# A change to a kernel

A Trainium2 kernel in Tile for eight cores. Each change is traced through the code before it is run; then its result is given, and at the end why.

## The inputs

From the reference program:

~~~python
D_MODEL = 2048
BATCH = 1
SEQ = 512
DEPTH = 1
CHUNK = 64
CONV_WIDTH = D_MODEL
CONV_K = 3
SSM_WIDTH = D_MODEL // 2
SSM_GROUP = 16
SSM_GROUPS = SSM_WIDTH // SSM_GROUP
SSM_STATE = 64
DT_MIN = 0.001
DT_MAX = 0.1
RMS_EPS = 1e-6
_SIZES = (CONV_WIDTH, CONV_WIDTH, CONV_WIDTH, CONV_WIDTH,
          SSM_WIDTH, SSM_WIDTH,
          D_MODEL, D_MODEL)
N_IN = int(sum(_SIZES))
SPLITS = tuple(int(s) for s in np.cumsum(_SIZES)[:-1])
D_MIX = D_MODEL
WIDTH_A = D_MIX // 2
WIDTH_B = D_MIX - WIDTH_A
CHUNK_2 = 128
HEADS_A = 8
DH_A = WIDTH_A // HEADS_A
HEADS_B = 16
DH_B = WIDTH_B // HEADS_B
Q_BLOCK = 128
EPS = 1e-6
SPLIT_SIZES = (WIDTH_A, WIDTH_A, WIDTH_A, WIDTH_B, WIDTH_B, WIDTH_B, WIDTH_B, HEADS_B)
D_IN = sum(SPLIT_SIZES)
_drawn_inputs = setup_float32
def setup_float32(seed=0):
    out = dict(first_inputs(seed))
    for name, value in second_inputs(seed + 1).items():
        if name != "x":
            out[name + "_2"] = value
    return out
def setup_float32(seed=0):
    import zlib
    import numpy as np
    out = dict(_drawn_inputs(seed))
    spreads = {}
    factors = {'norm_g': 5.152,
     'a_re': 64.0,
     'a_im': 64.0,
     'log_dt': 64.0,
     'b_re': 64.0,
     'b_im': 64.0,
     'c_re': 64.0,
     'c_im': 64.0,
     'b_glu': 200.0,
     'b_ada_2': 4.881,
     'ln_v_b_2': 8.0,
     'd_skip': 3.435,
     'w_glu': 4.84,
     'w_out_b': 2.993}
    for name, (base, spread) in spreads.items():
        noise = np.random.default_rng([zlib.crc32(name.encode()), seed]).standard_normal(out[name].shape)
        drawn = base * np.exp(spread * noise) if base else spread * noise
        out[name] = __import__('jax').numpy.asarray(drawn.astype(out[name].dtype))
    for name, factor in factors.items():
        out[name] = (out[name] * factor).astype(out[name].dtype)
    return out
def setup_inputs():
    return {k: jnp.asarray(v).astype(jnp.bfloat16) for k, v in setup_float32(0).items()}
~~~

## The kernel

This version passes the check below. Parts that the changes do not touch are left out, as marked.

~~~python
import math
import numpy as np
import concourse.bass as bass
from concourse import mybir
_AX = ("core_a", "core_b", "hbm")
def input_shard_spec():
    col3 = (None, None, _AX)
    grp = (None, _AX, None)
    return {
        "x": col3, "norm_g": (None, _AX),
        "conv_w": col3, "w_out_a": col3, "w_glu": col3, "w_out_b": col3, "w_o": col3, "w_out_2": col3,
        "a_re": grp, "a_im": grp, "log_dt": (None, _AX),
        "b_re": (None, _AX, None, None), "b_im": (None, _AX, None, None),
        "c_re": (None, _AX, None, None), "c_im": (None, _AX, None, None),
        "d_skip": grp, "b_glu": (None, _AX), "final_g": (_AX,),
        "norm_g_2": (None, _AX), "ln_v_g_2": (None, _AX), "ln_v_b_2": (None, _AX),
        "w_s_2": (None, _AX, None, None), "b_s_2": (None, _AX, None), "b_f_2": (None, _AX),
        "final_g_2": (_AX,),
    }
def kernel(tc, ins, outs):
    nc = tc.nc
    BF, F32 = mybir.dt.bfloat16, mybir.dt.float32
    A = mybir.AluOpType
    ACT = mybir.ActivationFunctionType
    X = mybir.AxisListType.X
    V, S, G, T, SY = nc.vector, nc.scalar, nc.gpsimd, nc.tensor, nc.sync
    out = outs[0]
    GRP = [list(range(8))]
    D, EPS, TWO_PI = 2048, 1e-6, 6.283184
    MAGIC = 12582912.0
# ... lines 31 to 46 left out
    with es:
# ... lines 48 to 52 left out
        paux = es.enter_context(tc.psum_pool(name="paux", bufs=3))
        ET = mybir.EngineType
        es.enter_context(tc.manual_schedule(engines={ET.PE, ET.DVE, ET.Activation, ET.SP, ET.Pool}))
        def acc(shape, dt=F32):
            return pacc.tile(shape, dt, name="acc", tag="acc")
        def aux(shape, dt=F32):
            return paux.tile(shape, dt, name="aux", tag="aux")
        def sb(shape, dt, name, tag=None, bufs=None):
            kw = {}
            if bufs:
                kw["bufs"] = bufs
            return ap_.tile(shape, dt, name=name, tag=tag or name, **kw)
        def table(name):
            S.preload_act_table_set(name)
        xs = sb([128, 4, 256], BF, "xs", tag="xq")
        SY.dma_start(out=xs[:], in_=ins["x"][0].rearrange("(k p) n -> p k n", p=128))
        cb = cp.tile([128, 448], BF, name="cb")
        S.dma_start(out=cb[:, 0:192], in_=cb_d[:, 0:192])
        gcb = cp.tile([128, 2], BF, name="gcb")
        S.dma_start(out=gcb[:], in_=ins["norm_g"][0].rearrange("(b p) -> p b", p=128))
        pid = SY.partition_id()
        def slab(i):
            return wp.tile([128, 16, 258 if i == 5 else 256], BF, name="w", tag="w%d" % i)
        def wcol(src, off, n):
            return src[0, :, bass.ds(pid * n + off, n)].rearrange("(k p) n -> p k n", p=128)
        def wfull(src):
            return src[0].rearrange("(k p) n -> p k n", p=128)
        w_v = slab(0)
        wv_src = ins["w_in"][0, :, bass.ds(pid * 256, 256)].rearrange("(r c p) n -> p r c n", c=2, p=128)
# ... lines 82 to 84 left out
        prow2 = cp.tile([8, 128], BF, name="prow2")
        SY.dma_start(out=prow2[0:4, :], in_=ins["a_re"][0].rearrange("(q a) p -> q (a p)", a=2))
        SY.dma_start(out=prow2[4:8, :], in_=ins["a_im"][0].rearrange("(q a) p -> q (a p)", a=2))
        ldt = cp.tile([4, 2], BF, name="ldt")
        SY.dma_start(out=ldt[:], in_=ins["log_dt"][0].rearrange("(q a) -> q a", a=2))
        prow = cp.tile([64, 128], BF, name="prow")
# ... lines 91 to 98 left out
        cf = cp.tile([128, 580], F32, name="cf")
        epst = cp.tile([128, 2], F32, name="epst")
        uf, blk16, glm, gpm = cf[:, 0:128], cf[:, 128:256], cf[:, 256:384], cf[:, 384:388]
        identf, iota = cf[:, 388:516], cf[:, 516:580]
        epsc = epst[:, 0:1]
        wz = sb([128, 512], BF, "wz", tag="rho")
        V.memset(wz[:], 0.0)
        V.memset(epst[:, 0:1], EPS)
# ... lines 107 to 109 left out
        def warm(n):
            for _ in range(n):
                T.matmul(p_wz[:], lhsT=wz[:, 0:128], rhs=wz[:], start=True, stop=True)
# ... lines 113 to 117 left out
        gcol = cp.tile([128, 2], F32, name="gcol")
# ... lines 119 to 121 left out
        hT = gp_.tile([128, 8, 2, 512], BF, name="hT", tag="gA")
        sxg = gp_.tile([128, 8, 4], F32, name="sxg")
        shg = gp_.tile([128, 8, 2], F32, name="shg")
        ybg = gp_.tile([128, 8, 512], BF, name="ybg")
        yag = gp_.tile([128, 8, 2, 512], BF, name="yag", tag="gB")
        yb2g = gp_.tile([128, 8, 512], BF, name="yb2g")
        def bc(cc, i, dst, src, pat):
            cc.remote_dma_broadcast_einops(dst, src, remote_sem=cc.sems[i], repeat=pat)
            cc.wait_inc(cc.sems[i], 16, acquire=[dst])
        _ctx = es.enter_context(contextlib.ExitStack())
        cc = _ctx.enter_context(tc.collective(replica_groups=GRP, shared_outs=[hT[:], sxg[:], shg[:], ybg[:], yag[:], yb2g[:]], sems=10))
        for c in range(2):
            p_x = aux([128, 4, 128], BF)
            for k in range(4):
                T.transpose(p_x[:, k], xs[:, k, 128 * c:128 * c + 128], identb)
            for hh in range(2):
                o = slice(256 * hh, 256 * hh + 256)
                V.tensor_scalar(hown[:, c, o], p_x[:, 2 * hh:2 * hh + 2].rearrange("p k t -> p (k t)"), gcol[:, c:c + 1], None, A.mult)
                bc(cc, 2 * c + hh, hT[:, :, c, o], hown[:, c, o], "R p t -> S p R t")
                if c + hh == 0:
                    V.tensor_copy(w_v[0:1, 9, 0:1], hown[0:1, 0, 0:1])
                    SY.dma_start(out=wv_dst[:, 4:8, 1], in_=wv_src[:, 4:8, 1])
                    SY.dma_start(out=cb[:, 192:448], in_=cb_d[:, 192:448])
                    bc(cc, 9, sxg[:], ssq[:], "R p k -> S p R k")
            S.copy(xot[:, c], p_x[:].rearrange("p k t -> p (k t)"))
        xotf = xot
        warm(7)
        bre = cp.tile([128, 4, 16], BF, name="bre")
        bim = cp.tile([128, 4, 16], BF, name="bim")
# ... lines 151 to 156 left out
        def gated_slab(i):
            t = slab(i)
            V.tensor_copy(t[0:1, 0, 0:1], hown[0:1, 1, 511:512])
            return t
        w_cg = gated_slab(1)
        for q in range(2):
# ... lines 163 to 171 left out
        cfb = cp.tile([128, 388], BF, name="cfb")
        SY.dma_start(out=cfb[:], in_=cf_d[:, :])
        cld = cp.tile([128, 2, 2, 64], BF, name="cld")
# ... lines 175 to 181 left out
        def load_ad(s):
            t = slab(0) if s == 2 else gated_slab((4, 6)[s])
            SY.dma_start(out=t[:, :, 0:256], in_=wcol(ins["w_ada_2"], 2048 * s, 256))
            w_ad.append(t)
# ... lines 186 to 194 left out
        bad_bc = cp.tile([128, 256], BF, name="bad_bc")
        SY.dma_start(out=bad_bc[:], in_=ins["b_ada_2"][0, bass.ds(pid * 256 + 4096, 256)].unsqueeze(0).partition_broadcast(128))
        fg_bc = cp.tile([128, 256], BF, name="fg_bc")
        SY.dma_start(out=fg_bc[:], in_=ins["final_g"][:].unsqueeze(0).partition_broadcast(128))
        fg2_bc = cp.tile([128, 256], BF, name="fg2_bc")
        SY.dma_start(out=fg2_bc[:], in_=ins["final_g_2"][:].unsqueeze(0).partition_broadcast(128))
        lnb_bc = cp.tile([128, 128], BF, name="lnb_bc")
        SY.dma_start(out=lnb_bc[:], in_=ins["ln_v_b_2"][:, :].partition_broadcast(128))
        bf_bc = cp.tile([128, 2], BF, name="bf_bc")
        SY.dma_start(out=bf_bc[:], in_=ins["b_f_2"][:, :].partition_broadcast(128))
        wsl = cp.tile([128, 128], BF, name="wsl")
        SY.dma_start(out=wsl[:], in_=ins["w_s_2"][0, 0])
        bsr = cp.tile([1, 128], BF, name="bsr")
# ... lines 208 to 224 left out
        def load_late(src, which):
# ... lines 226 to 233 left out
            elif which == "g2":
                late["g2"] = slab(3)
                V.tensor_copy(late["g2"][0:1, 0, 0:1], src)
                for q in range(2):
                    SY.dma_start(out=late["g2"][:, 8 * q:8 * q + 8, 0:128], in_=wcol(ins["w_in_2"], 6144, 128)[:, 8 * q:8 * q + 8])
            else:
                late["w2"] = slab(4)
                V.tensor_copy(late["w2"][0:1, 0, 0:1], src)
                for q in range(2):
                    SY.dma_start(out=late["w2"][:, 8 * q:8 * q + 8, 0:256], in_=wfull(ins["w_out_2"])[:, 8 * q:8 * q + 8])
        def proj(w, coff):
            ps = acc([128, 512])
            for kt in range(16):
                T.matmul(ps[:], lhsT=w[:, kt, coff:coff + 128], rhs=hT[:, kt // 2, kt % 2, :], start=(kt == 0), stop=(kt == 15))
            return ps
        ps_v = [acc([128, 512]) for _ in range(2)]
        def v_piece(c, hh):
            o = slice(256 * hh, 256 * hh + 256)
            for b in range(2):
                for r in range(8):
                    T.matmul(ps_v[b][:, o], lhsT=w_v[:, 2 * r + c, 128 * b:128 * b + 128], rhs=hT[:, r, c, o],
                             start=(r + c + hh == 0), stop=(r + c == 8), skip_group_check=True)
# ... lines 256 to 260 left out
        ldrow = cp.tile([4, 2, 64], BF, name="ldrow")
        V.tensor_copy(ldrow[:], ldt[:].unsqueeze(2).to_broadcast([4, 2, 64]))
        pc = cp.tile([128, 8], F32, name="pc")
# ... lines 264 to 289 left out
        def turns(ap, scr):
            V.tensor_scalar(scr, ap, MAGIC, MAGIC, A.add, A.subtract)
            yield
            V.tensor_tensor(ap, ap, scr, A.subtract)
        def weave(*gens):
            gens = list(gens)
            while gens:
                for g in list(gens):
                    try:
                        next(g)
                    except StopIteration:
                        gens.remove(g)
# ... lines 302 to 322 left out
        def split2(dst, src):
            V.tensor_copy(dst[:, 0], src)
            V.tensor_tensor(dst[:, 1], src, dst[:, 0], A.subtract)
        def bcast_rows(ps, hl, n):
            for k in range(n):
                for w in range(2):
                    T.matmul(ps[:, 128 * k:128 * k + 128], lhsT=hl[:, w, k:k + 1].to_broadcast([128, 128]), rhs=identb,
                             start=(k + w == 0), stop=(w == 1), skip_group_check=True)
        def scales():
            V.tensor_copy(sxs[:, 0], sx[:])
            yield
            V.tensor_tensor(sxs[:, 1], sx[:], sxs[:, 0], A.subtract)
            yield
# ... lines 336 to 359 left out
        v_piece(1, 1)
        rho = sb([128, 4, 2, 64], F32, "rho")
        G.tensor_copy(rho[:].rearrange("p g r n -> p g (r n)"), mag[:, 8, :].unsqueeze(2).to_broadcast([128, 4, 128]))
        G.memset(rho[:, :, :, 0:1], 0.0)
        er = sb([128, 9, 4], F32, "er")
        ei = sb([128, 9, 4], F32, "ei")
# ... lines 366 to 382 left out
        V.tensor_tensor(qi[:], qi[:], den[:], A.mult)
        b4 = lambda t: t.unsqueeze(2).to_broadcast([128, 4, 16])
        brr = sb([128, 4, 16], F32, "brr")
        bri = sb([128, 4, 16], F32, "bri")
# ... lines 387 to 392 left out
        V.tensor_tensor(brr[:], brr[:], s64[:, 1], A.subtract)
        e8 = lambda t: t[:, 0:8, :].unsqueeze(3).to_broadcast([128, 8, 4, 16])
        b8 = lambda t: t[:].unsqueeze(1).to_broadcast([128, 8, 4, 16])
        ba1 = sb([128, 8, 4, 16], F32, "ba1", tag="t4a")
        ba2 = sb([128, 8, 4, 16], F32, "ba2", tag="t4b")
# ... lines 398 to 407 left out
        for ri, src in ((0, ba1[:]), (1, bap[:, 0])):
            for a in range(2):
                sl = slice(64 * a, 64 * a + 64)
                S.copy(baz[sl, :, ri, :, a, :], src[sl])
        bazf = baz[:].rearrange("p t r g a c -> p t r (g a c)")
        sinn = trg[:, 0, 36:292].rearrange("p (g n) -> p g n", g=4)
# ... lines 414 to 422 left out
        qc = cp.tile([128, 34], F32, name="qc")
# ... lines 424 to 427 left out
        V.tensor_scalar(bgh[:], qc[:, 33:34], 0.5, None, A.mult)
        cwc = lambda k, b: cwh[:, 2 * k + b:2 * k + b + 1]
        for b in range(2):
            S.activation(cn[:, b], cv[:, b, 0:512], ACT.Copy, scale=cwc(0, b))
        cnd = sb([128, 16], F32, "cnd")
        S.activation(cnd[:], qc[:, 0:16], ACT.Tanh, scale=0.5)
        def conv(b):
            V.scalar_tensor_tensor(cn[:, b], cv[:, b, 1:513], cwc(1, b), cn[:, b], A.mult, A.add)
            V.scalar_tensor_tensor(cn[:, b], cv[:, b, 2:514], cwc(2, b), cn[:, b], A.mult, A.add)
            G.tensor_tensor(cn[:, b], cn[:, b], rx[:], A.mult)
# ... lines 438 to 447 left out
        for ri in range(2):
# ... lines 449 to 451 left out
            if ri == 0:
                V.tensor_copy(bt[:, ri], p_bt[:])
            else:
                S.copy(bt[:, ri], p_bt[:])
        ctb = sb([128, 2, 128], BF, "ctb")
# ... lines 457 to 468 left out
        for ri in range(2):
            for j in range(8):
                for g in range(4):
                    gs = slice(32 * g, 32 * g + 32)
                    T.matmul(p_v[g][:, ri], lhsT=bt[gs, ri, 7 - j], rhs=ut[gs, :, j], start=(ri + j == 0), stop=(j == 7),
                             skip_group_check=True, tile_position=(32 * g, 0))
        ctm = sb([128, 2, 128], F32, "ctm")
        G.tensor_tensor(ctm[:], ctb[:], glm.unsqueeze(1).to_broadcast([128, 2, 128]), A.mult)
        cow = sb([128, 2, 4, 16], F32, "cow")
        ctv = ctm[:].rearrange("p r (g a c) -> p r g a c", g=4, a=2)
        G.tensor_tensor(cow[:], ctv[:, :, :, 0], ctv[:, :, :, 1], A.add)
        cmx = sb([128, 4, 2, 8, 2, 16], BF, "cmx")
        co = lambda ri: cow[:, ri].unsqueeze(2).to_broadcast([128, 4, 8, 16])
        e9 = lambda t: t[:, 1:9, :].rearrange("p j g -> p g j").unsqueeze(3).to_broadcast([128, 4, 8, 16])
        c1s = []
        for ri, (i1, i2, op) in enumerate(((0, 1, A.add), (1, 0, A.subtract))):
# ... lines 485 to 489 left out
            c1s.append(c1)
        sv = sb([128, 4, 2, 64], F32, "sv")
        s2 = sb([128, 4, 2, 64], F32, "s2", tag="hown")
        for g in range(4):
            V.tensor_tensor(sv[:, g], p_v[g][:], cosn[:, g].unsqueeze(1).to_broadcast([128, 2, 64]), A.mult)
            V.tensor_tensor(s2[:, g, 0], p_v[g][:, 1], sinn[:, g], A.mult)
            V.tensor_tensor(s2[:, g, 1], p_v[g][:, 0], sinn[:, g], A.mult)
        V.tensor_tensor(sv[:, :, 0], sv[:, :, 0], s2[:, :, 0], A.add)
        V.tensor_tensor(sv[:, :, 1], sv[:, :, 1], s2[:, :, 1], A.subtract)
        ss = sb([128, 4, 2, 64], F32, "ss", tag="ang")
        fl = lambda t: t[:].rearrange("p g r n -> p (g r n)")
        V.tensor_tensor_scan(fl(ss), fl(rho), fl(sv), 0.0, A.mult, A.add)
        kl = sb([128, 8, 128], BF, "kl")
        dg0 = sb([128, 128], F32, "dg0", tag="shb")
        for hh in range(2):
            p_k = aux([128, 4, 128])
            for t in range(4):
                for ri in range(2):
                    T.matmul(p_k[:, t], lhsT=bazf[:, 4 * hh + t, ri], rhs=ctb[:, ri], start=(ri == 0), stop=(ri == 1))
            S.copy(kl[:, 4 * hh:4 * hh + 4], p_k[:])
        G.tensor_scalar(dg0[:], identf, qc[:, 32:33], None, A.mult)
        G.tensor_tensor(kl[:], kl[:], blk16.unsqueeze(1).to_broadcast([128, 8, 128]), A.mult)
        G.tensor_tensor(kl[:, 0], kl[:, 0], dg0[:], A.add)
        for ri in range(2):
            for a in range(2):
                S.activation(cmx[:, :, ri, :, a, :], c1s[ri][:], ACT.Copy, scale=glm[:, 16 * a:16 * a + 1])
        p_m = aux([128, 6])
        def ada_mv(s):
            for b in range(2):
                for kt in range(16):
                    T.matmul(p_m[:, 2 * s + b:2 * s + b + 1], lhsT=w_ad[s][:, kt, 128 * b:128 * b + 128], rhs=cndb[:, kt:kt + 1],
                             start=(kt == 0), stop=(kt == 15), skip_group_check=True)
        for b in range(2):
            ps = proj(w_bg, 128 * b)
            ada_mv(b)
            if b == 0:
                V.tensor_tensor(sv[:], ss[:], cosn.unsqueeze(2).to_broadcast([128, 4, 2, 64]), A.mult)
                V.tensor_tensor(s2[:, :, 0], ss[:, :, 1], sinn, A.mult)
                V.tensor_tensor(s2[:, :, 1], ss[:, :, 0], sinn, A.mult)
                V.tensor_tensor(sp[:, :, 0, 1:64], sv[:, :, 0, 0:63], s2[:, :, 0, 0:63], A.subtract)
                V.tensor_tensor(sp[:, :, 1, 1:64], sv[:, :, 1, 0:63], s2[:, :, 1, 0:63], A.add)
            V.tensor_tensor(cn[:, b], ps[:], cn[:, b], A.mult)
        V.scalar_tensor_tensor(zbs[:], zth[:], 1.0, zr[:], A.add, A.mult)
        md = sb([128, 4], F32, "md")
        V.tensor_tensor(md[:], p_m[:, 0:4], qc[:, 20:24], A.add)
        bc(cc, 8, shg[:], md[:, 0:2], "R p b -> S p R b")
        coef = sb([128, 2], F32, "coef")
        V.tensor_scalar(coef[:], md[:, 2:4], 1.0, None, A.add)
# ... lines 538 to 540 left out
        for t in range(8):
            T.matmul(p_y[:, :, t:8], lhsT=kl[:, t], rhs=ut[:, :, 0:8 - t], start=(t == 0), stop=False, skip_group_check=True)
        def za(b):
            ps = proj(w_za, 128 * b)
            zt = sb([128, 512], BF, "zt", tag="sgz", bufs=2)
            zr = sb([128, 512], F32, "zr", tag=("zr1", "zr0")[b])
            V.tensor_tensor(zr[:], ps[:], rx[:], A.mult)
            S.activation(zt[:], zr[:], ACT.Tanh, scale=0.5)
            zp = sb([128, 512], BF, "zp", tag=("yb2", "sgl")[b])
            V.scalar_tensor_tensor(zp[:], zt[:], 1.0, zr[:], A.add, A.mult)
            V.tensor_tensor(ya[:, b], zp[:], cn[:, b], A.mult)
            bc(cc, 4 + b, yag[:, :, b], ya[:, b], "R p t -> S p R t")
        za(0)
        ada_mv(2)
        ghl = sb([128, 2, 2], BF, "ghl")
        split2(ghl, p_m[:, 4:6])
        for g in range(4):
            for j in range(8):
                for ri in range(2):
                    T.matmul(p_y[32 * g:32 * g + 32, :, j], lhsT=cmx[:, g, ri, j].rearrange("p a c -> p (a c)"), rhs=sp[:, g, ri],
                             start=False, stop=(ri == 1 and j == 7), skip_group_check=True, tile_position=(0, 32 * g))
        yb = sb([128, 512], BF, "yb")
        table("gelu_apprx_tanh_and_others")
        S.activation(yb[:], p_y[:].rearrange("p n j -> p (n j)"), ACT.Gelu_apprx_tanh)
        bc(cc, 6, ybg[:], yb[:], "R p t -> S p R t")
        za(1)
        p_g = aux([128, 256])
# ... lines 568 to 572 left out
        def sgate(dst, w, b):
            ps = proj(w, 128 * b)
            zr = sb([128, 512], F32, "zr", tag=("zr1", "zr0")[b])
            V.tensor_tensor(zr[:], ps[:], rx[:], A.mult)
            S.activation(dst[:, b], zr[:], ACT.Tanh, scale=0.5)
# ... lines 578 to 583 left out
        ps = acc([128, 512])
# ... lines 585 to 590 left out
        V.scalar_tensor_tensor(yb2[:], sgl[:], 0.25, zbs[:], A.mult, A.mult)
        bc(cc, 7, yb2g[:], yb2[:], "R p t -> S p R t")
        p_b = aux([128, 128])
        T.matmul(p_b[:], lhsT=lnb_bc[:], rhs=wt[:], start=True, stop=False)
# ... lines 595 to 602 left out
        mg = gp_.tile([128, 2, 2, 8, 256], BF, name="mg", tag="gA")
        h2g = gp_.tile([128, 2, 2, 8, 258], BF, name="h2g")
        stg = gp_.tile([128, 2, 8, 4], F32, name="stg")
        cc = _ctx.enter_context(tc.collective(replica_groups=GRP, shared_outs=[mg[:], h2g[:], stg[:]], sems=10))
        mo = sb([128, 2, 2, 256], BF, "mo", tag="t4b")
        for h in range(2):
# ... lines 609 to 627 left out
            for b in range(2):
                V.scalar_tensor_tensor(m12s[b][:, 1], sgb[:, b, tk], 1.0, pbs[b][:], A.add, A.mult)
                V.tensor_tensor(mo[:, h, b], m12s[b][:, 0], m12s[b][:, 1], A.add)
                bc(cc, 2 * h + b, mg[:, h, b], mo[:, h, b], "R p t -> S p R t")
        load_late(mo[0:1, 1, 1, 0:1], "g")
        FB = ((w_qk, 0), (w_qk, 128), (late["ug"], 0), (late["ug"], 128))
# ... lines 634 to 641 left out
        def shift_a():
            p_s = aux([128, 4])
            for i, o in enumerate((0, 130)):
                for kt in range(16):
                    T.matmul(p_s[:, i:i + 1], lhsT=w_nv[:, kt, o:o + 128], rhs=sht[:, kt:kt + 1], start=(kt == 0), stop=(kt == 15))
            for kt in range(16):
                T.matmul(p_s[:, 2:4], lhsT=sht[:, kt:kt + 1].to_broadcast([128, 128]), rhs=w_nv[:, kt, 128:130], start=(kt == 0), stop=(kt == 15))
            split2(shl, p_s[:, 0:2])
            V.tensor_tensor(shb[:, 128:130], p_s[:, 2:4], bf_bc[:], A.add)
        def shift_b():
            p_sh = aux([128, 256])
            bcast_rows(p_sh, shl, 2)
            S.copy(shb[:, 0:128], p_sh[:, 0:128])
            S.copy(shb[:, 130:258], p_sh[:, 128:256])
        x1 = [sb([128, 512], BF, "x1", tag=("zr0", "zr1")[b]) for b in range(2)]
        h2o = sb([128, 2, 2, 256], BF, "h2o", tag="kl")
        sqs = [sb([128, 2, 2, 256], BF, "sq", tag=("sv", "ang")[h]) for h in range(2)]
        def w_o(h, b):
            tk = slice(256 * h, 256 * h + 256)
            ps = acc([128, 256])
            for k in range(2):
                for r in range(8):
                    T.matmul(ps[:], lhsT=w_wo[:, 2 * r + k, 128 * b:128 * b + 128], rhs=mg[:, h, k, r],
                             start=(r + k == 0), stop=(r + k == 8))
            V.scalar_tensor_tensor(x1[b][:, tk], ps[:], 0.5, xotf[:, b, tk], A.mult, A.add)
            V.tensor_scalar(h2o[:, h, b], x1[b][:, tk], coef[:, b:b + 1], None, A.mult)
            bc(cc, 4 + 2 * h + b, h2g[:, h, b, :, 0:256], h2o[:, h, b], "R p t -> S p R t")
            S.activation(sqs[h][:, 0, b], x1[b][:, tk], ACT.Square)
            S.activation(sqs[h][:, 1, b], x1[b][:, tk], ACT.Square, scale=qc[:, 16 + b:17 + b])
        def w_o_stats(h):
            p_st = aux([128, 4])
            for t in range(2):
                for q in range(2):
                    for b in range(2):
                        T.matmul(p_st[:, 2 * t + q:2 * t + q + 1], lhsT=sqs[h][:, q, b, 128 * t:128 * t + 128], rhs=onesb[:, 0:1],
                                 start=(b == 0), stop=(b == 1))
            sto = sb([128, 4], F32, "sto", bufs=2)
            V.tensor_copy(sto[:], p_st[:])
            bc(cc, 8 + h, stg[:, h], sto[:], "R p s -> S p R s")
        w_o(0, 0)
        w_o(0, 1)
        load_late(h2o[0:1, 0, 1, 0:1], "g2")
        FB = FB + ((late["g2"], 0),)
        shift_a()
        w_o(1, 0)
        shift_b()
        w_o_stats(0)
        w_o(1, 1)
        load_late(h2o[0:1, 1, 1, 0:1], "w2")
        w_w2 = late["w2"]
        rs1 = sb([128, 2, 2, 2], F32, "rs1")
        rb = sb([128, 512], F32, "rb", tag="rx")
        vn = sb([128, 4, 128], BF, "vn", tag="yb")
        qz = sb([128, 2, 512], BF, "qz", tag="ya")
        V.memset(qz[64:128, 0], 0.0)
        V.memset(qz[0:64, 1], 0.0)
        kt_ = sb([128, 512], BF, "kt_", tag="cn")
        nf = sb([128, 2, 512], F32, "nf", tag="baz")
        x1n = sb([128, 4, 256], F32, "x1n", tag="cmx")
        I32 = mybir.dt.int32
        def rsq(x, shape, E, n=3):
            y = sb(shape, F32, "rsy", bufs=2)
            u = sb(shape, F32, "rsu", bufs=2)
            E.tensor_scalar(y[:].bitcast(I32), x.bitcast(I32), -0.5, float(0x5F3759DF), A.mult, A.add)
            yield
            for it in range(n):
                E.tensor_tensor(u[:], y[:], y[:], A.mult)
                yield
                if E is V:
                    V.scalar_tensor_tensor(u[:], u[:], -0.5, x, A.mult, A.mult)
                    yield
                    V.scalar_tensor_tensor(x if it == n - 1 else y[:], u[:], 1.5, y[:], A.add, A.mult)
                    yield
                else:
                    E.tensor_tensor(u[:], u[:], x, A.mult)
                    E.tensor_scalar(u[:], u[:], -0.5, 1.5, A.mult, A.add)
                    E.tensor_tensor(x if it == n - 1 else y[:], u[:], y[:], A.mult)
        R1 = lambda tb: rs1[:, tb // 2, tb % 2, 0:1]
        RR = lambda tb: rs1[:, tb // 2, tb % 2, 1:2]
        dgs = {}
        def stats(h):
            st = sb([128, 2, 2], F32, "st", bufs=2)
            V.tensor_reduce(st[:].rearrange("p t s -> p (t s)"), stg[:, h].rearrange("p r s -> p s r"), X, A.add)
            yield
            q = rs1[:, h]
            V.tensor_scalar(q[:, :, 0], st[:, :, 0], 1.0 / D, EPS, A.mult, A.add)
            yield
            V.tensor_scalar(q[:, :, 1], st[:, :, 1], 1.0 / D, None, A.mult)
            yield
            V.scalar_tensor_tensor(q[:, :, 1], q[:, :, 0], EPS, q[:, :, 1], A.mult, A.add)
            yield
            yield from rsq(q, [128, 2, 2], V)
            dg = sb([128, 2, 2], BF, "dg", bufs=2)
            V.tensor_copy(dg[:, 0], q[:, :, 1])
            yield
            V.tensor_tensor(dg[:, 1], q[:, :, 1], dg[:, 0], A.subtract)
            dgs[h] = dg
        def stats2(h):
            p_r = aux([128, 256])
            bcast_rows(p_r, dgs[h], 2)
            S.copy(rb[:, 256 * h:256 * h + 256], p_r[:])
        lst = [sb([128, 2, 2], F32, "lst", bufs=2) for _ in range(2)]
        gvs = [sb([128, 2, 128], F32, "gv_", tag=("vs", "cv")[h]) for h in range(2)]
        tvs = [sb([128, 2, 130], F32, "tv", bufs=2) for h in range(2)]
        def nv_mm(h, t):
            ps = acc([128, 258])
            for k in range(2):
                for r in range(8):
                    T.matmul(ps[:], lhsT=h2g[:, h, k, r, 128 * t:128 * t + 128], rhs=w_nv[:, 2 * r + k],
                             start=(r + k == 0), stop=(r + k == 8))
            return ps
        def nv_ev(h, t, ps):
            tb = 2 * h + t
            tv, gv_ = tvs[h], gvs[h]
            V.scalar_tensor_tensor(tv[:, t], ps[:, 0:130], RR(tb), shb[:, 0:130], A.mult, A.add)
            V.scalar_tensor_tensor(vn[:, tb], ps[:, 130:258], RR(tb), shb[:, 130:258], A.mult, A.add)
            S.activation(gv_[:, t], tv[:, t, 0:128], ACT.Gelu, accum_out=lst[h][:, t, 0:1])
            sj = sb([128, 128], BF, "sj", tag="ctb")
            S.activation(sj[:], gv_[:, t], ACT.Square, accum_out=lst[h][:, t, 1:2])
            if t == 1:
                bc(cc, h, lng[:, h], lst[h][:].rearrange("p t s -> p (t s)"), "R p s -> S p R s")
        def fm_mm(h, i, mid=None):
            w, o = FB[i]
            n = 256 if h else 257
            ps = acc([128, n])
            for k in range(2):
                if k and mid:
                    mid()
                for r in range(8):
                    T.matmul(ps[:], lhsT=w[:, 2 * r + k, o:o + 128], rhs=h2g[:, h, k, r, 0:n], start=(r + k == 0), stop=(r + k == 8))
            if h == 0:
                V.tensor_copy(bfm[:, i:i + 1], ps[:, 256:257])
                if i == 0:
                    V.tensor_scalar(bfm[:, 5:6], ps[:, 256:257], -0.125, None, A.mult)
                if i > 2:
                    V.tensor_scalar(bfh[:, i:i + 1], ps[:, 256:257], 0.5, None, A.mult)
            return ps
        def fm_t(h, i, ps):
            t = sb([128, 256], F32, "fmt", tag=("ut", "sp", "sgl")[i % 3])
            V.tensor_tensor(t[:], ps[:, 0:256], rb[:, 256 * h:256 * h + 256], A.mult)
            return t
        def q_ev(h, ps):
            t = fm_t(h, 0, ps)
            for hd in range(2):
                hs = slice(64 * hd, 64 * hd + 64)
                S.activation(qz[hs, hd, 256 * h:256 * h + 256], t[hs], ACT.Identity, scale=-0.125, bias=bfm[hs, 5:6])
        def k_ev(h, ps):
            t = fm_t(h, 1, ps)
            S.activation(kt_[:, 256 * h:256 * h + 256], t[:], ACT.Identity, bias=bfm[:, 1:2])
        quads = [sb([128, 4, 256], F32, "quad", tag=("um", "xq")[h]) for h in range(2)]
        yos = [sb([128, 2, 256], BF, "yo", tag=("yb2", "zbs")[h]) for h in range(2)]
        def u_ev(h, ps):
            t = fm_t(h, 2, ps)
            S.activation(quads[h][:, 0], t[:], ACT.Gelu, bias=bfm[:, 2:3])
        def ga1(h, ps):
            t = fm_t(h, 3, ps)
            S.activation(quads[h][:, 1], t[:], ACT.Tanh, scale=0.5, bias=bfh[:, 3:4])
            return t
        def ga2(h, t):
            qd = quads[h]
            V.tensor_scalar(qd[:, 2], t[:], bfm[:, 3:4], None, A.add)
            V.scalar_tensor_tensor(qd[:, 2], qd[:, 1], 1.0, qd[:, 2], A.add, A.mult)
            V.tensor_tensor(qd[:, 0], qd[:, 0], qd[:, 2], A.mult)
        def gb1(h, ps):
            qd = quads[h]
            t = fm_t(h, 4, ps)
            S.activation(qd[:, 1], t[:], ACT.Tanh, scale=0.5, bias=bfh[:, 4:5])
            return t
        def gb2(h, t, mid=None):
            qd = quads[h]
            V.tensor_scalar(qd[:, 3], t[:], bfm[:, 4:5], None, A.add)
            if mid:
                mid()
            V.scalar_tensor_tensor(qd[:, 3], qd[:, 1], 1.0, qd[:, 3], A.add, A.mult)
        def sg1(h, i, ps):
            w = quads[h][:, i - 1]
            t = fm_t(h, i, ps)
            V.tensor_scalar(w, t[:], bfm[:, i:i + 1], -40.0, A.add, A.max)
            S.activation(w, w, ACT.Exp, scale=-1.0)
            S.activation(w, w, ACT.Ln, bias=epst[:, 1:2])
            S.activation(w, w, ACT.Exp, scale=-1.0)
            return t
        def sg2(h, i, t):
            qd = quads[h]
            V.scalar_tensor_tensor(qd[:, i - 1], t[:], bfm[:, i:i + 1], qd[:, i - 1], A.add, A.mult)
            if i == 3:
                V.scalar_tensor_tensor(qd[:, 0], qd[:, 0], 2.0, qd[:, 2], A.mult, A.mult)
        mns, vls, mus, mxs = {}, {}, {}, {}
        def forget_a(h):
            zf = tvs[h][:, :, 128:130]
            mn = sb([128, 2, 2], F32, "mn", bufs=2)
            V.scalar_tensor_tensor(mn[:], zf, -1.0, zf, A.mult, A.min)
            S.activation(mn[:], mn[:], ACT.Exp)
            S.activation(mn[:], mn[:], ACT.Ln, bias=epst[:, 1:2])
            V.tensor_scalar(zf, zf, 0.0, None, A.min)
            mns[h] = mn
        def forget_m(h):
            zf, mn = tvs[h][:, :, 128:130], mns[h]
            V.tensor_tensor(mn[:], zf, mn[:], A.subtract)
            mh = sb([128, 2, 2, 2], BF, "mh", bufs=2)
            V.tensor_copy(mh[:, 0], mn[:])
            V.tensor_tensor(mh[:, 1], mn[:], mh[:, 0], A.subtract)
            mns[h] = mh
        def forget_b(h):
            mh = mns[h]
            p_f = aux([128, 2, 2, 128])
            for t in range(2):
                for hd in range(2):
                    for w in range(2):
                        T.matmul(p_f[:, t, hd], lhsT=mh[:, w, t, hd:hd + 1].to_broadcast([128, 128]), rhs=cfb[:, 0:128],
                                 start=(w == 0), stop=(w == 1))
            for t in range(2):
                a0 = 256 * h + 128 * t
                if a0 == 0:
                    S.copy(nf[:, :, 0:128], p_f[:, 0])
                    continue
                for hd in range(2):
                    S.activation(nf[:, hd, a0:a0 + 128], p_f[:, t, hd], ACT.Identity, bias=nf[:, hd, a0 - 1:a0])
        def sgu(h, E):
            ls = sb([128, 2, 2], F32, "ls", bufs=2)
            V.tensor_reduce(ls[:].rearrange("p t s -> p (t s)"), lng[:, h].rearrange("p r s -> p s r"), X, A.add)
            yield
            mu = sb([128, 2], F32, "mu", bufs=2)
            E.tensor_scalar(mu[:], ls[:, :, 0], 1.0 / 1024, None, A.mult)
            yield
            vr = sb([128, 2], F32, "vr", bufs=2)
            E.tensor_tensor(vr[:], mu[:], mu[:], A.mult)
            yield
            E.tensor_scalar(ls[:, :, 1], ls[:, :, 1], 1.0 / 1024, None, A.mult)
            E.tensor_tensor(vr[:], ls[:, :, 1], vr[:], A.subtract)
            yield
            E.tensor_scalar(vr[:], vr[:], 0.0, EPS, A.max, A.add)
            yield
            yield from rsq(vr[:], [128, 2], E)
            mus[h] = (mu, vr)
        def sgu_v(h):
            mu, vr = mus[h]
            vls[h] = []
            for t in range(2):
                vl = sb([128, 128], BF, "vl", bufs=2)
                V.tensor_scalar(vl[:], gvs[h][:, t], mu[:, t:t + 1], vr[:, t:t + 1], A.subtract, A.mult)
                vls[h].append(vl)
        def sgu2(h):
            ps = aux([128, 256])
            for t in range(2):
                T.matmul(ps[:, 128 * t:128 * t + 128], lhsT=vls[h][t][:], rhs=wt[:], start=True, stop=True)
            mx_ = sb([128, 2, 128], F32, "mx_")
            V.scalar_tensor_tensor(mx_[:], ps[:].rearrange("p (t c) -> p t c", t=2), lg5[:],
                                   btl[:].unsqueeze(1).to_broadcast([128, 2, 128]), A.mult, A.add)
            mxs[h] = mx_
        def sgu3(h):
            mx_ = mxs[h]
            V.tensor_tensor(yos[h][:, 0], mx_[:].rearrange("p t c -> p (t c)"), quads[h][:, 0], A.mult)
            bc(cc, 2 + 2 * h, yg[:, h, 0], yos[h][:, 0], "R p t -> S p R t")
        prs, sms, ons = {}, {}, {}
        def att_l(qb):
            K = 128 * (qb + 1)
            prs[qb] = sb([128, 2, 512], BF, "pr", tag=("t4a", "hown")[qb % 2])
            sms[qb] = sb([128, 4], F32, "sm", bufs=2)
            for hd in range(2):
                hs = slice(64 * hd, 64 * hd + 64)
                ps = acc([128, 512])
                T.matmul(ps[:, 0:K], lhsT=qz[:, hd, 128 * qb:128 * qb + 128], rhs=kt_[:, 0:K], start=True, stop=False, skip_group_check=True)
                T.matmul(ps[:, K - 128:K], lhsT=identb, rhs=cmask, start=False, stop=True, skip_group_check=True)
                lg = sb([128, 512], F32, "lg", tag=("ang", "trg")[hd])
                mx = sms[qb][:, hd:hd + 1]
                sm = sms[qb][:, 2 + hd:3 + hd]
                V.tensor_tensor_reduce(lg[:, 0:K], ps[:, 0:K], nf[:, hd, 0:K], 1.0, 3.0e38, A.add, A.min, mx)
                S.activation(prs[qb][:, hd, 0:K], lg[:, 0:K], ACT.Exp, scale=-1.0, bias=mx, accum_out=sm)
        ptl = {}
        def att_t(qb):
            ptl[qb] = []
            V.reciprocal(sms[qb][:, 2:4], sms[qb][:, 2:4])
            for hd in range(2):
                pt = aux([128, 4, 128], BF)
                for kb in range(qb + 1):
                    T.transpose(pt[:, kb], prs[qb][:, hd, 128 * kb:128 * kb + 128], identb)
                pts = sb([128, 4, 128], BF, "pts", tag=("kl", "rho")[hd])
                (S.copy if hd and qb > 2 else V.tensor_copy)(pts[:, 0:qb + 1], pt[:, 0:qb + 1])
                ptl[qb].append(pts)
        def att_v(qb):
            on = sb([128, 128], BF, "on", bufs=2)
            po = aux([128, 128])
            for hd in range(2):
                hs = slice(64 * hd, 64 * hd + 64)
                for kb in range(qb + 1):
                    T.matmul(po[:, hs], lhsT=ptl[qb][hd][:, kb], rhs=vn[:, kb, hs], start=(kb == 0), stop=(kb == qb))
            V.scalar_tensor_tensor(on[:].rearrange("p (h d) -> p h d", h=2), po[:].rearrange("p (h d) -> p h d", h=2), 0.5 if qb < 2 else 1.0,
                                   sms[qb][:, 2:4].unsqueeze(2).to_broadcast([128, 2, 64]), A.mult, A.mult)
            ons[qb] = on
        def att_f(qb):
            h, t = qb // 2, qb % 2
            o = slice(128 * t, 128 * t + 128)
            p_o = aux([128, 128], BF)
            T.transpose(p_o[:], ons[qb][:], identb)
            V.tensor_tensor(yos[h][:, 1, o], p_o[:], quads[h][:, 3, o], A.mult)
            bc(cc, (3, 14, 5, 15)[qb], yg[:, h, 1, :, o], yos[h][:, 1, o], "R p t -> S p R t")
        pfin = {}
        def w2(tb, a, lo=0, hi=8):
            h, t = tb // 2, tb % 2
            first = tb not in pfin
            if first:
                pfin[tb] = acc([128, 256])
            for r in range(lo, hi):
                T.matmul(pfin[tb][:], lhsT=yg[:, h, a, r, 128 * t:128 * t + 128], rhs=w_w2[:, 8 * a + r, 0:256],
                         start=(a == 0 and r == 0), stop=(a == 1 and r == 7))
        def run(g):
            for _ in g:
                pass
        pays, sos, oos = {}, {}, {}
        def final_a(tb):
            ps = pfin[tb]
            x2 = sb([128, 256], F32, "x2", tag="sgz", bufs=2)
            V.tensor_tensor(x2[:], ps[:], x1n[:, tb], A.add)
            pay = sb([128, 256], BF, "pay", bufs=2)
            sj2 = sb([128, 256], BF, "sj2", tag="ctb")
            ps2 = sb([128, 1], F32, "ps2", bufs=2)
            S.activation(sj2[:], x2[:], ACT.Square, accum_out=ps2[:])
            V.tensor_tensor(pay[:], x2[:], fg2_bc[:], A.mult)
            pays[tb] = (pay, ps2)
        def final_b(tb):
            pay, ps2 = pays[tb]
            bc(cc, 10 + tb, osg[:, tb], ps2[:], "R p c -> S p (R c)")
            bc(cc, 6 + tb, og[:, tb], pay[:], "R p c -> S p R c")
        def final(tb):
            final_a(tb)
            final_b(tb)
        def out_scale(tb):
            so = sb([128, 1], F32, "so", bufs=2)
            V.tensor_reduce(so[:], osg[:, tb], X, A.add)
            S.activation(so[:], so[:], ACT.Ln, scale=1.0 / D, bias=epsc)
            S.activation(so[:], so[:], ACT.Exp, scale=-0.5)
            sos[tb] = so
        def out_part(tb, q, E, n=4):
            if tb not in oos:
                oos[tb] = sb([128, 8, 256], BF, "oo", tag=("um", "bt", "xq", "baz")[tb])
            oo, so = oos[tb], sos[tb]
            sl = slice(n * q, n * q + n)
            if E is V:
                V.tensor_scalar(oo[:, sl], og[:, tb, sl], so[:], None, A.mult)
            else:
                S.activation(oo[:, sl], og[:, tb, sl], ACT.Copy, scale=so[:])
            SY.dma_start(out=out[0, 128 * tb:128 * tb + 128, 256 * n * q:256 * n * (q + 1)],
                         in_=oo[:, sl].rearrange("p r c -> p (r c)"))
        def gate_w2(i):
            G.tensor_tensor(w_w2[:, 2 * i:2 * i + 2, 0:256], w_w2[:, 2 * i:2 * i + 2, 0:256],
                            gate[:].unsqueeze(1).to_broadcast([128, 2, 256]), A.mult)
        def resid(tb):
            p_xn = aux([128, 256], BF)
            for b in range(2):
                T.transpose(p_xn[:, 128 * b:128 * b + 128], x1[b][:, 128 * tb:128 * tb + 128], identb)
            V.scalar_tensor_tensor(x1n[:, tb], p_xn[:], R1(tb), fg_bc[:], A.mult, A.mult)
        table("gelu_and_others")
        run(stats(0))
        ps0 = nv_mm(0, 0)
        w_o_stats(1)
        _ctx.close()
        yg = gp_.tile([128, 2, 2, 8, 256], BF, name="yg", tag="gB")
        og = gp_.tile([128, 4, 8, 256], BF, name="og", tag="gA")
        osg = gp_.tile([128, 4, 8], F32, name="osg")
        lng = gp_.tile([128, 2, 8, 4], F32, name="lng")
        cc = _ctx.enter_context(tc.collective(replica_groups=GRP, shared_outs=[yg[:], og[:], osg[:], lng[:]], sems=16))
        nv_ev(0, 0, ps0)
        nv_ev(0, 1, nv_mm(0, 1))
        psu = fm_mm(0, 2)
        stats2(0)
        u_ev(0, psu)
        table("natural_log_exp_and_others")
        forget_a(0)
        table("exp_and_others")
        psq = fm_mm(0, 0)
        gate_w2(0)
        gate_w2(1)
        forget_m(0)
        q_ev(0, psq)
        psk = fm_mm(0, 1)
        k_ev(0, psk)
        weave(stats(1), sgu(0, V))
        sgu_v(0)
        for i in range(2, 8):
            gate_w2(i)
        psa = fm_mm(0, 3)
        forget_b(0)
        ga2(0, ga1(0, psa))
        psb = fm_mm(0, 4)
        stats2(1)
        att_l(0)
        gb2(0, gb1(0, psb))
        psn = nv_mm(1, 0)
        sgu2(0)
        sgu3(0)
        att_l(1)
        psn1 = nv_mm(1, 1)
        att_t(0)
        table("gelu_and_others")
        nv_ev(1, 0, psn)
        psu = fm_mm(1, 2)
        nv_ev(1, 1, psn1)
        att_v(0)
        att_t(1)
        u_ev(1, psu)
        table("natural_log_exp_and_others")
        forget_a(1)
        psq = fm_mm(1, 0)
        att_f(0)
        run(sgu(1, G))
        att_v(1)
        q_ev(1, psq)
        forget_m(1)
        psk = fm_mm(1, 1)
        att_f(1)
        k_ev(1, psk)
        forget_b(1)
        resid(0)
        resid(1)
        w2(0, 0)
        w2(0, 1)
        final(0)
        att_l(3)
        att_l(2)
        sgu_v(1)
        psa = fm_mm(1, 3)
        ta_ = sg1(1, 3, psa)
        sgu2(1)
        att_t(3)
        out_scale(0)
        sg2(1, 3, ta_)
        sgu3(1)
        psb = fm_mm(1, 4)
        out_part(0, 0, S)
        att_t(2)
        att_v(3)
        tb_ = sg1(1, 4, psb)
        w2(1, 0)
        att_v(2)
        sg2(1, 4, tb_)
        att_f(3)
        out_part(0, 1, S)
        w2(1, 1, 0, 4)
        att_f(2)
        w2(1, 1, 4, 8)
        final(1)
        resid(3)
        resid(2)
        w2(3, 0)
        w2(2, 0)
        w2(3, 1)
        out_scale(1)
        out_part(1, 0, V)
        out_part(1, 1, V)
        final(3)
        w2(2, 1)
        final(2)
        out_scale(3)
        out_part(3, 0, V)
        out_part(3, 1, V)
        out_scale(2)
        for q in range(4):
            out_part(2, q, V, 2)
        _ctx.close()
~~~

## The check

Each version is built for the chip and then run in the instruction-level simulator with its race detector on. The run must end, and the outputs must be finite and agree with the reference within bounds. A version can fail by a data race, a semaphore race, a deadlock, NaN or inf, wrong values, a read of memory that it has not written, or a refusal by the build. The simulator fills memory that was never written with NaN and refuses most reads of bytes that still belong to an earlier tile. Tile gives a tile its slot at its first write; tiles of one tag take their slots in the order in which the code first writes them, while other ready work may be reordered; a deadlock over slots is found when the kernel is built.

## Change 1, to the kernel above

~~~diff
--- before.py
+++ after.py
@@ -813,19 +813,15 @@
             if mid:
                 mid()
             V.scalar_tensor_tensor(qd[:, 3], qd[:, 1], 1.0, qd[:, 3], A.add, A.mult)
-        def sg1(h, i, ps):
+        def sg1(h, i, t):
             w = quads[h][:, i - 1]
-            t = fm_t(h, i, ps)
             V.tensor_scalar(w, t[:], bfm[:, i:i + 1], -40.0, A.add, A.max)
             S.activation(w, w, ACT.Exp, scale=-1.0)
             S.activation(w, w, ACT.Ln, bias=epst[:, 1:2])
             S.activation(w, w, ACT.Exp, scale=-1.0)
-            return t
         def sg2(h, i, t):
             qd = quads[h]
             V.scalar_tensor_tensor(qd[:, i - 1], t[:], bfm[:, i:i + 1], qd[:, i - 1], A.add, A.mult)
-            if i == 3:
-                V.scalar_tensor_tensor(qd[:, 0], qd[:, 0], 2.0, qd[:, 2], A.mult, A.mult)
         mns, vls, mus, mxs = {}, {}, {}, {}
         def forget_a(h):
             zf = tvs[h][:, :, 128:130]
@@ -892,6 +888,11 @@
         def sgu3(h):
             mx_ = mxs[h]
             V.tensor_tensor(yos[h][:, 0], mx_[:].rearrange("p t c -> p (t c)"), quads[h][:, 0], A.mult)
+            bc(cc, 2 + 2 * h, yg[:, h, 0], yos[h][:, 0], "R p t -> S p R t")
+        def sgu_u(h):
+            V.tensor_tensor(quads[h][:, 0], mxs[h][:].rearrange("p t c -> p (t c)"), quads[h][:, 0], A.mult)
+        def sgu_y(h):
+            V.scalar_tensor_tensor(yos[h][:, 0], quads[h][:, 0], 2.0, quads[h][:, 2], A.mult, A.mult)
             bc(cc, 2 + 2 * h, yg[:, h, 0], yos[h][:, 0], "R p t -> S p R t")
         prs, sms, ons = {}, {}, {}
         def att_l(qb):
@@ -936,15 +937,16 @@
             T.transpose(p_o[:], ons[qb][:], identb)
             V.tensor_tensor(yos[h][:, 1, o], p_o[:], quads[h][:, 3, o], A.mult)
             bc(cc, (3, 14, 5, 15)[qb], yg[:, h, 1, :, o], yos[h][:, 1, o], "R p t -> S p R t")
-        pfin = {}
+        pfin, nmm = {}, {}
         def w2(tb, a, lo=0, hi=8):
             h, t = tb // 2, tb % 2
-            first = tb not in pfin
-            if first:
+            if tb not in pfin:
                 pfin[tb] = acc([128, 256])
+                nmm[tb] = 0
             for r in range(lo, hi):
                 T.matmul(pfin[tb][:], lhsT=yg[:, h, a, r, 128 * t:128 * t + 128], rhs=w_w2[:, 8 * a + r, 0:256],
-                         start=(a == 0 and r == 0), stop=(a == 1 and r == 7))
+                         start=(nmm[tb] == 0), stop=(nmm[tb] == 15))
+                nmm[tb] += 1
         def run(g):
             for _ in g:
                 pass
@@ -977,8 +979,8 @@
                 oos[tb] = sb([128, 8, 256], BF, "oo", tag=("um", "bt", "xq", "baz")[tb])
             oo, so = oos[tb], sos[tb]
             sl = slice(n * q, n * q + n)
-            if E is V:
-                V.tensor_scalar(oo[:, sl], og[:, tb, sl], so[:], None, A.mult)
+            if E is not S:
+                E.tensor_scalar(oo[:, sl], og[:, tb, sl], so[:], None, A.mult)
             else:
                 S.activation(oo[:, sl], og[:, tb, sl], ACT.Copy, scale=so[:])
             SY.dma_start(out=out[0, 128 * tb:128 * tb + 128, 256 * n * q:256 * n * (q + 1)],
@@ -1059,38 +1061,40 @@
         final(0)
         att_l(3)
         att_l(2)
+        psb = fm_mm(1, 4)
+        tb_ = fm_t(1, 4, psb)
+        att_t(3)
+        sg1(1, 4, tb_)
         sgu_v(1)
-        psa = fm_mm(1, 3)
-        ta_ = sg1(1, 3, psa)
+        out_scale(0)
+        out_part(0, 0, G)
+        psa = fm_mm(1, 3, lambda: att_t(2))
+        ta_ = fm_t(1, 3, psa)
         sgu2(1)
-        att_t(3)
-        out_scale(0)
+        sg2(1, 4, tb_)
+        sg1(1, 3, ta_)
+        att_v(3)
+        att_v(2)
+        sgu_u(1)
+        w2(1, 0, 0, 4)
+        att_f(3)
+        att_f(2)
         sg2(1, 3, ta_)
-        sgu3(1)
-        psb = fm_mm(1, 4)
-        out_part(0, 0, S)
-        att_t(2)
-        att_v(3)
-        tb_ = sg1(1, 4, psb)
-        w2(1, 0)
-        att_v(2)
-        sg2(1, 4, tb_)
-        att_f(3)
+        sgu_y(1)
+        w2(1, 0, 4, 8)
         out_part(0, 1, S)
-        w2(1, 1, 0, 4)
-        att_f(2)
-        w2(1, 1, 4, 8)
+        w2(1, 1)
         final(1)
         resid(3)
         resid(2)
+        w2(3, 1)
+        w2(2, 1)
         w2(3, 0)
-        w2(2, 0)
-        w2(3, 1)
         out_scale(1)
         out_part(1, 0, V)
         out_part(1, 1, V)
         final(3)
-        w2(2, 1)
+        w2(2, 0)
         final(2)
         out_scale(3)
         out_part(3, 0, V)
~~~

### Trace

1. The diff, hunk by hunk.
   - `sg1` takes an evaluated tile `t` instead of `ps` and returns nothing. `sg2` loses its product into `quads[h][:, 0]`.
   - `sgu_u` and `sgu_y` are new: both on `quads[h][:, 0]`, the second writes `yos[h][:, 0]` and broadcasts on semaphore 2 + 2h.
   - `w2` takes start and stop from a counter `nmm[tb]`, on the `acc` tile `pfin[tb]`.
   - `out_part` admits GpSimd: reads `og`, `so`; writes `oo`.
   - The tail is reordered: gate b before gate a, `att_t(2)` inside `fm_mm(1, 3)`, `sgu2(1)` after that, then `att_v(3)`, `att_v(2)`. It touches tags `ut`, `sp`, `kl`, `rho` and the pools `acc` and `aux`. `w2(3, 1)` and `w2(2, 1)` now precede their a = 0 halves.

2. Gate arithmetic. Previously `qd0 = qd0 * 2 * qd2` came in `sg2`, then `mx_ * qd0`. Now `sgu_u` gives mx·u and `sgu_y` gives (mx·u)·2·`quads[1][:, 2]`. The product is the same up to rounding. `quads[1][:, 2]` is finished by `sg2(1, 3, ta_)`, which stands before `sgu_y(1)`. `mxs[1]` is written in `sgu2(1)`, before `sgu_u(1)`. `quads[1][:, 3]` is finished by `sg2(1, 4, tb_)` before `att_f(3)` and `att_f(2)`. Values are sound.

3. Do two live `fmt` tiles share a slot? `("ut", "sp", "sgl")[i % 3]`: i = 4 gives `sp`, i = 3 gives `ut`. Earlier owners are `fm_t(1, 1)` and `fm_t(1, 0)`, read by `k_ev` and `q_ev` well before. No clash.

4. The `w2` counter. For tb = 1: calls of 4, 4 and 8 matmuls, so nmm runs 0 to 15; start at 0, stop at 15. For tb = 3: `w2(3, 1)` takes 0 to 7 and `w2(3, 0)` takes 8 to 15. For tb = 2 likewise. For tb = 0: 8 and 8. Each group opens its bank once, in its own tile, so the flags agree with the order of issue.

5. GpSimd in `out_part(0, 0, G)`: `og`, `so` and `oo` are all in SBUF, so the Trainium skill's ban on GpSimd touching PSUM is not met. `so` comes from `out_scale(0)` on the line before. The `um` tag was `quads[0]`, last read in `att_f(1)`, long before. Tile orders the release.

6. Now `att_t(2)` inside `fm_mm`. Its transposes go to `aux` tiles; the open accumulation is in an `acc` tile, in another bank since two live tiles do not share one. The flags of the open group are not disturbed. `mid()` runs at k = 1, after eight matmuls. The data question closes; the slot question remains.

7. Slots of `pts`. `pts = sb([128, 4, 128], BF, "pts", tag=("kl", "rho")[hd])` passes no `bufs`. The line that opens `ap_` is left out, yet tiles meant to have two slots write `bufs=2` and others alternate tag names by hand (`("ang", "trg")[hd]`), so a single slot per plain tag is the reading the code supports. `att_t(3)` fills `kl` and `rho`. `att_t(2)` needs the same two, and the release of the old pair needs the reads in `att_v(3)`: `lhsT=ptl[qb][hd][:, kb]`. Hence the two copies of `att_t(2)` must wait for `att_v(3)` on TensorE. For qb = 2, `(S.copy if hd and qb > 2 else V.tensor_copy)` puts both copies on VectorE.

8. Did that wait already exist? Yes: before the change `att_t(2)` also preceded `att_v(3)`. What TensorE did between them then: nothing that takes an `aux` slot. `sgu2(1)` stood before `att_t(3)`. So with `paux` at `bufs=3`, two slots held the tiles `pt` of `att_t(2)` and the third was free for `po`. `att_v(3)` ran, released `kl` and `rho`, and the copies followed.

9. The same count after the change. `aux` tiles in order of first write: pt(3, 0), pt(3, 1), pt(2, 0), pt(2, 1), the `ps` of `sgu2(1)`, then `po` of `att_v(3)`.
   - pt(3, 0) is released by a VectorE copy and pt(3, 1) by a ScalarE copy; both stand before `sg1(1, 4, tb_)`, and their targets `kl` and `rho` were last read by `att_v(1)`. Both come free.
   - pt(2, 0), pt(2, 1) and `ps` then occupy all three slots.
   - `po` needs one of them.

10. Which of the three can be released first? pt(2, 0) needs the VectorE copy into `kl`, which waits for `att_v(3)` matmuls that write `po`. pt(2, 1) needs the copy into `rho`, the same. `ps` needs `V.scalar_tensor_tensor(mx_[:], ps[:]...)` in `sgu2(1)`, which in VectorE's written order stands behind both copies: `att_t(2)`'s reciprocal and copies, then `fm_t(1, 3)`, then `mx_`. In that written order a copy that waits holds `mx_` behind it.

11. Could scheduling move `mx_` ahead? The kernel enters `tc.manual_schedule(engines={ET.PE, ET.DVE, ...})` covering every compute engine, whose plain sense is that each engine keeps the written order. If VectorE work were free to move, `mx_` depends only on `vl`, `lg5` and `btl` and could go first, and the cycle would open. With the written order kept it cannot. On TensorE, `ps` likewise precedes `po` in first-write order, so `po` cannot take the third slot earlier.

12. The cycle in full: VectorE copy pt(2, 0) to `kl` waits for the release of pts(3, 0); that release waits for `att_v(3)` on TensorE; `att_v(3)` waits for an `aux` slot; every `aux` slot waits for VectorE work at or behind that copy. ScalarE and GpSimd hold no part that breaks it.

13. Remaining places. `att_v(2)` after `att_v(3)` would find a slot once the evacuation ran. `acc`: `fm_mm(1, 4)` and `fm_mm(1, 3)` are evacuated by `fm_t`. `att_f(3)` and `att_f(2)` use semaphores 15 and 5, and `sgu_y(1)` uses 4, once each. `sgu3(0)` keeps semaphore 2. No further fault appears.

14. Weighing. The slot cycle follows from three `aux` slots, single-slot `kl` and `rho`, and `sgu2(1)` moved between `att_t(2)` and `att_v(3)`. It is independent of timing. The doubt is the unseen default of `ap_` and how far written order binds. The forecast is a deadlock over slots, to be found when the kernel is built.

Verdict before the run: it deadlocks (chance of passing: 10 in 100).

### Result

The version deadlocked.

~~~text
concourse.bass_interp.DeadlockException: Deadlock detected!
Tile aux_2139 (needed by I-2140, InstMatmult from kernel.py::929) is waiting for a slot of tag 'aux' (without tag= or offset=, a tile's tag is its name) of pool 'paux' (bufs=3); all of that tag's slots are held by aux_2106, aux_2112, aux_2128.
Tile pts_2110 (needed by I-2111, InstTensorCopy from kernel.py::921) is waiting for a slot of tag 'kl' of pool 'act' (bufs=1); all of that tag's slots are held by pts_2072.
If the tiles on a line above must be live at the same time, raise bufs= for their tag or give some of them another tag.
Core 0, ins I-2117, InstTensorCopy from kernel.py::921 deadlocked waiting for instruction I-2111, InstTensorCopy from kernel.py::921 to start in instruction I-2117
Core 0, ins I-2127, InstTensorTensor from kernel.py::781 deadlocked waiting for instruction I-2117, InstTensorCopy from kernel.py::921 to start in instruction I-2127
Core 0, ins I-2132, InstTensorScalarPtr from kernel.py::885 deadlocked waiting for instruction I-2127, InstTensorTensor from kernel.py::781 to start in instruction I-2132
Core 0, ins I-2133, InstTensorScalarPtr from kernel.py::824 deadlocked waiting for instruction I-2132, InstTensorScalarPtr from kernel.py::885 to start in instruction I-2133
Core 0, ins I-2134, InstTensorScalarPtr from kernel.py::818 deadlocked waiting for instruction I-2127, InstTensorTensor from kernel.py::781 to complete in instruction I-2134
Core 0, ins I-2134, InstTensorScalarPtr from kernel.py::818 deadlocked waiting for instruction I-2133, InstTensorScalarPtr from kernel.py::824 to start in instruction I-2134
Core 0, ins I-2135, InstActivation from kernel.py::819 deadlocked waiting for instruction I-2134, InstTensorScalarPtr from kernel.py::818 to complete in instruction I-2135
Core 0, ins I-2136, InstActivation from kernel.py::820 deadlocked waiting for instruction I-2135, InstActivation from kernel.py::819 to complete in instruction I-2136
[cut]
~~~

## Trying a fix

Steps 9 to 12 found it: `aux_2139` is `po` of `att_v(3)`; holders `aux_2106`, `aux_2112` are the `pt` tiles of `att_t(2)`, `aux_2128` is `ps` of `sgu2(1)`; I-2111 wants `kl` from `pts_2072`. Moving `sgu2(1)` behind `att_v(3)` leaves `po` the third slot.

~~~diff
--- before.py
+++ after.py
@@ -1071,8 +1071,8 @@
         psa = fm_mm(1, 3, lambda: att_t(2))
         ta_ = fm_t(1, 3, psa)
-        sgu2(1)
         sg2(1, 4, tb_)
         sg1(1, 3, ta_)
         att_v(3)
+        sgu2(1)
         att_v(2)
         sgu_u(1)
~~~

Two `pt` tiles of `att_t(2)` and `po` fill the three `aux` slots. `att_v(3)` can then read and free `kl` and `rho`, the VectorE copies follow, and `ps` takes a slot of a copied `pt`. `mxs[1]` is still written before `sgu_u(1)`. `acc` use is unchanged, and `psa` waits only for those copies. The remaining risk is a fault later in the reordered tail that the deadlock hid; the recount of semaphores and `w2` flags shows none. Chance of passing: 88 in 100.

The patched version passed the check.

The run confirms that the cycle is gone and that no second fault appears in the check; the patched version was not run on a chip. The patch cures the fault. It gives up only the place of `sgu2(1)` ahead of `att_v(3)`. Standing before `fm_mm(1, 3, lambda: att_t(2))` it would likely serve too, untested. "`psa` waits only for those copies" is too narrow: `fm_t(1, 3, psa)` also waits for its own matmuls.

## Why change 1 failed

Tile frees a slot only after every access to the tile in it, and each engine under `tc.manual_schedule` keeps its written order. The message does not print the release rule, but its VectorE chain of waits to start shows that the order binds. Before the change, `sgu2(1)` stood ahead of `att_t(3)` and `att_v(3)` came with no `aux` tile after `att_t(2)`, so a slot stayed free for `po`.

On a chip. The build stops while the instructions are being ordered, so no program exists and nothing reaches a chip.

The trace in hindsight. Steps 7 to 12 decided it, with the count of three `aux` slots in steps 9 and 10. One false detail: step 11 says `mx_` "depends only on `vl`, `lg5` and `btl`". It reads `ps`, whose matmuls also take `rhs=wt[:]`; the conclusion does not change. The two doubts of step 14 are settled by the message: it prints `bufs=1` for pool `act`, and its waits to start show that the written order of VectorE binds. Step 13 named no second fault, and the patched version showed none.

To carry over. When a change moves a tile's first write between an instruction that must wait for a slot of another tag and the accesses that release that slot, count the slots of the moved tile's own tag that are held at that moment, including those of tiles whose last use stands at or behind the waiting instruction in the same engine's written order. The releasing accesses must still find any slot that they need.
